# A change to a kernel

A Trainium2 kernel in raw Bass. Each change is traced through the code before it is run; then its result is given, and at the end why.

## The inputs

From the reference program:

~~~python
D_MODEL = 1024
BATCH = 1
SEQ = 256
DEPTH = 2
N_CONV_LAYERS = DEPTH // 2
N_ATTN_LAYERS = DEPTH - N_CONV_LAYERS
N_HEADS = 8
HEAD_DIM = D_MODEL // (2 * N_HEADS)
V_HEAD_DIM = 2 * HEAD_DIM
CONV_WIDTH = 31
FFN_CONV_WIDTH = 3
D_FF = ((8 * D_MODEL // 3 + 255) // 256) * 256
N_BUCKETS = 32
MAX_DISTANCE = 128
MAX_EXACT = N_BUCKETS // 2
Q_BLOCK = 128
EPS = 1e-6
N_MIXERS = 2
CHUNK = 64
RMS_EPS = 1e-6
RWKV_HEAD = 64
RWKV_HEADS = D_MODEL // RWKV_HEAD
DECAY_LORA = max(32, int(round(1.8 * D_MODEL ** 0.5 / 32)) * 32)
A_LORA = max(32, int(round(1.8 * D_MODEL ** 0.5 / 32)) * 32)
GATE_LORA = max(32, int(round(0.6 * D_MODEL ** 0.8 / 32)) * 32)
GN_EPS = 64e-5
N_SHIFT_MIX = 6
SGU_BLOCK = 128
D_SGU = D_MODEL
SGU_GROUPS = 8
SGU_GROUP_DIM = D_SGU // SGU_GROUPS
LN_EPS = 1e-5
D_FF_2 = -(-8 * D_MODEL // (3 * 256)) * 256
N_A = (DEPTH + 1) // N_MIXERS + (0 if N_MIXERS == 2 else 0)
N_B = DEPTH // N_MIXERS
_drawn_inputs = setup_inputs
def setup_inputs(seed=0):
    out = dict(first_inputs(seed))
    for name, value in second_inputs(seed + 1).items():
        if name != "x":
            out[name + "_2"] = value
    return out
def setup_inputs(seed=0):
    import zlib
    import numpy as np
    out = dict(_drawn_inputs(seed))
    spreads = {}
    factors = {'cm_b1': 2.966, 'rwkv_gn_b_2': 3.584, 'sgu_b_in_2': 4.847, 'sgu_ln_b_2': 8.0}
    for name, (base, spread) in spreads.items():
        noise = np.random.default_rng([zlib.crc32(name.encode()), seed]).standard_normal(out[name].shape)
        drawn = base * np.exp(spread * noise) if base else spread * noise
        out[name] = __import__('jax').numpy.asarray(drawn.astype(out[name].dtype))
    for name, factor in factors.items():
        out[name] = (out[name] * factor).astype(out[name].dtype)
    return out
~~~

## The kernel

This version passes the check below. Parts that the changes do not touch are left out, as marked.

~~~python
from contextlib import ExitStack
import math
import numpy as np
import concourse.bass as bass
from concourse import mybir
F32 = mybir.dt.float32
F32R = mybir.dt.float32r
ALU = mybir.AluOpType
ACT = mybir.ActivationFunctionType
AX_X = mybir.AxisListType.X
ds = bass.ds
P = 128
D = 1024
T = 256
DC = D // P
DFF = 2816
FC = DFF // P
TAPS = 31
TURNS = 288
WAVES = TURNS // 2
WT = 3
HEADS = 8
# ... lines 23 to 32 left out
SLOTS = 4
LEAD = 2
KT, KT_DOWN = DC, FC // 2
# ... lines 36 to 45 left out
START, COUNT, TILES, OWN = {}, {}, {}, {}
_at, _own = 0, {KT: 0, KT_DOWN: 0}
for _n, _c, _k in PHASES:
    START[_n], COUNT[_n], TILES[_n], OWN[_n] = _at, _c, _k, _own[_k]
# ... lines 50 to 55 left out
BESIDE_UNITS = {"conv_up": ([1, 1, 1, 1],) * 4, "conv_down": ([2, 1, 1, 0],) * 2, "ffn0_up": ([1, 0, 0, 0],) * (FC // 2),
                "ffn0_down": ([2, 1, 2, 0],) * 4, "att_v": ([1, 1, 1, 1],) * 2, "att_k": ([1, 1, 1, 0],) * 2,
                "att_q": ([1, 1, 1, 0],) * 2, "att_out": ([1, 1, 1, 0], [1, 1, 0, 0])}
LOOPED = "ffn0_up"
# ... lines 60 to 97 left out
CCOL = {}
# ... lines 99 to 143 left out
def program(nc, w8, w11, wmod, par, con, xin, relb, crow, lora_in, lora_out, sgu_ws, sgu_bs, out):
    scratch = nc.dram_tensor("rel_bias_rows", (HEADS, 384), F32, kind="Internal").ap()
    with ExitStack() as ctx:
        used = {}
        def S(name):
            if name not in used:
                used[name] = ctx.enter_context(nc.semaphore(name))
            return used[name]
# ... lines 152 to 158 left out
        UW = KT_DOWN * P
        raw = fixed("raw", [P, SLOTS, UW])
        hi_at = top[0]
        hi = fixed("hi", [P, SLOTS, UW], F32R)
        lo_at = top[0]
        lo = fixed("lo", [P, SLOTS, UW], F32R)
        X = fixed("X", [P, DC, T])
# ... lines 166 to 169 left out
        inv = fixed("inv", [P, 2, T])
# ... lines 171 to 176 left out
        small = fixed("small", [P, 32])
# ... lines 178 to 187 left out
        Y = at(0, "Y", [P, DC, T])
        SQ = at(1, "SQ", [P, DC, T])
        HT = at(1, "HT", [P, DC, T])
        OH = at(2, "OH", [P, DC, T], F32R)
        OL = at(3, "OL", [P, DC, T], F32R)
# ... lines 193 to 232 left out
        O = at(4, "O", [P, HEADS, T])
# ... lines 234 to 287 left out
        ps01, ps23, ps45 = (ctx.enter_context(nc.psum_tensor(n, [P, 1024], F32)) for n in ("ps01", "ps23", "ps45"))
        PS = [x[:, 512 * n:512 * (n + 1)] for x in (ps01, ps23, ps45) for n in range(2)]
# ... lines 290 to 299 left out
        ident, ones, heads_ones = const("ident"), const("ones"), const("heads")
        raw_landed = [S(f"raw_landed{s}") for s in range(SLOTS)]
        mod_landed = [S(f"mod_landed{s}") for s in range(EARLY_SLOTS)]
        hi_made, lo_made = S("hi_made"), S("lo_made")
        mm_done, evac_done = S("mm_done"), S("evac_done")
        mod_done = S("mod_done")
        par_landed, con_landed, x_landed = S("par_landed"), S("con_landed"), S("x_landed")
        operand_ready = S("operand_ready")
        ready_at, n = {}, 0
# ... lines 309 to 320 left out
        def spread(x):
            return SPREAD[:, x * T:(x + 1) * T]
# ... lines 323 to 350 left out
        def wait(eng, sem, value):
            if isinstance(value, int) and value <= 0:
                return
            eng.wait_ge(sem, value)
        def bodies(eng, name, body, peel_first=False, peel_last=False, peel_all=False):
            n = COUNT[name] // SLOTS
            if peel_all:
                for i in range(n):
                    body(i, i == n - 1)
                return
            a, b = int(peel_first), n - int(peel_last)
            for i in range(min(a, n)):
                body(i, i == n - 1)
            if b - a > 1:
                with eng.Fori(a, b) as i:
                    body(i, False)
            elif b - a == 1:
                body(a, a == n - 1)
            if b < n and b >= a:
                body(b, True)
        def next_tiles(name):
# ... lines 372 to 378 stand in the diff
            def add(self, ins):
                ins.then_inc(self.sem, 1)
                self.n += 1
            def sync(self, but=0):
                self.eng.wait_ge(self.sem, self.n - but)
# ... lines 384 to 387 left out
        def _(sp):
# ... lines 389 to 396 left out
            def load_unit(name, i, r):
                kt = TILES[name]
# ... lines 399 to 436 left out
            def body(name, i):
                for r in range(SLOTS):
                    if r >= LEAD or name != "conv_up" or not isinstance(i, int) or i:
                        load_unit(name, i, r)
                    if r == SLOTS - 1:
                        rides = name, i, 0
                    elif isinstance(i, int) and i == 0:
                        before = NAMES[max(NAMES.index(name) - 1, 0)]
                        rides = before, COUNT[before] // SLOTS - 1, r + 1
                    else:
                        rides = name, i - 1, r + 1
                    if name == "conv_up" and isinstance(i, int) and i == 0 and r == SLOTS - 1:
                        sp.dma_start(tables[:], con[:, CCOL["to_waves"]:NTABLES]).then_inc(S("late_landed"), 16)
                        sp.dma_start(par_sb[:, COL["ffn_dw"]:], par[:, COL["ffn_dw"]:]).then_inc(S("late_landed"), 16)
                    if rides[0] != name or r == SLOTS - 1 or not isinstance(i, int) or i:
                        load_riders(*rides)
            for name in NAMES:
# ... lines 454 to 460 left out
                else:
                    bodies(sp, name, lambda i, last: body(name, i), peel_first=True,
                           peel_all=(name in BESIDE_UNITS and name != LOOPED))
# ... lines 464 to 468 left out
        def _(pe):
            def keep_busy(n, bank, width=T):
                for _ in range(n):
                    pe.matmul(PS[bank][:, 0:width], ones, con_sb[:, 0:width], start=True, stop=True)
# ... lines 473 to 502 left out
            def between_conv_units(i, r):
# ... lines 504 to 510 left out
            def amid_conv_unit(i, r):
# ... lines 512 to 514 left out
            def filter_waves():
# ... lines 516 to 523 left out
                for c in range(DC):
                    wait(pe, S("dft_hi"), c if c >= 2 else 0)
                    for a in range(2):
                        ins = pe.matmul((ps01 if c % 2 else ps23)[:, 512 * a:512 * a + TURNS], tapsT[:, c], of_taps[:, a],
# ... lines 528 to 553 stand in the diff
                        bank = PS[r - r % 2 if down else r]
                        pe.wait_ge(lo_made, u + 1)
                        if not (fresh and isinstance(i, int) and i == 0):
                            wait(pe, evac_done, u - 3)
                        elif r == 0:
                            pe.wait_ge(evac_done, start)
                        for k in range(kt):
                            if r == 0 or (down and r == 1):
                                pe.wait_ge(S("hidden_split") if down else operand_ready, ready_at[name] + k0 + k + 1)
                            w = slice(k * P, (k + 1) * P)
                            first = k == 0 and (not down or r % 2 == 0)
                            final = k == kt - 1 and (not down or r % 2 == 1)
                            pe.matmul(bank[:, 0:T], lo[:, r, w], oh[:, k0 + k], start=first, stop=False)
                            pe.matmul(bank[:, 0:T], hi[:, r, w], ol[:, k0 + k], start=False, stop=False)
# ... lines 568 to 581 stand in the diff
                return ins
            def spread_inverse(key, x):
                pe.wait_ge(S("inverse_made"), INVERSES[key])
                for h in range(2):
                    ins = pe.matmul(SPREAD[:, x * T + h * P:x * T + (h + 1) * P], tok[:, x, 2 + h:3 + h].to_broadcast([P, P]),
                                    ident, start=True, stop=True)
                ins.then_inc(S("inverse_spread"), 1)
            def norm(n, bank):
                for c in range(DC):
                    pe.wait_ge(S("xsq_ready"), DC * n + c + 1)
                    ins = token_sums(1, SQ[:, c], c == 0, c == DC - 1)
                    if c % 2 and c < DC - 1:
                        keep_busy(1, bank)
                ins.then_inc(S("xstat_done"), 1)
            def first_layer(name, n):
                def stat(k):
                    pe.wait_ge(S("xsq_ready"), DC * n + k + 1)
                    return token_sums(1, Y[:, k], k == 0, k == DC - 1)
# ... lines 600 to 616 stand in the diff
                spread_inverse(("y", n), 0)
                keep_busy(then, 7)
# ... lines 619 to 626 left out
            filter_waves()
# ... lines 628 to 634 stand in the diff
                    pe.matmul(PS[7][0:HEADS, 0:384], small[0:32, 16:24], con_sb[0:32, CCOL["bucket"]:CCOL["bucket"] + 384],
# ... lines 636 to 653 left out
            for c in range(DC):
                pe.wait_ge(S("centred_sq"), c + 1)
                ins = pe.matmul(PS[6][:, 0:T], ones, SQ[:, c], start=(c == 0), stop=(c == DC - 1))
            ins.then_inc(S("channel_var"), 1)
            keep_busy(9, 0)
            out_layer("conv_down", OH, OL, 0, 5, bias_rows)
            norm(1, 7)
# ... lines 661 to 667 stand in the diff
            def transposes(count, src, banks, base):
                for g in range(count):
# ... lines 670 to 674 left out
            pe.wait_ge(evac_done, START["att_k"])
# ... lines 676 to 714 left out
            for c in range(HEADS):
                pe.wait_ge(S("osq_ready"), c + 1)
                w = CCOL["whole_row"] + 7 - c
                ins = pe.matmul(PS[0][0:HEADS, 0:T], con_sb[:, w:w + HEADS], SQ[:, c], start=(c == 0), stop=(c == HEADS - 1))
            ins.then_inc(S("ostat_done"), 1)
            keep_busy(4, 7)
# ... lines 721 to 734 stand in the diff
            spread_inverse(("x", 4), 1)
            keep_busy(15, 7)
# ... lines 737 to 741 left out
            def kk_sum(c):
# ... lines 743 to 751 stand in the diff
                for j in range(2):
                    pe.wait_ge(S("xs_ready"), DC * j + k + 1)
                    ins = pe.matmul(PS[j][LORA * j:LORA * (j + 1), 0:T], l1[:, k, LORA * j:LORA * (j + 1)], xs[j][:, k],
# ... lines 755 to 761 stand in the diff
                    pe.wait_ge(S("xs_ready"), 2 * DC + k + 1)
# ... lines 763 to 765 left out
            for j in range(3 * DC):
                bank = PS[5 + j % 3]
                wait(pe, S("lora2_used"), j - 2)
# ... lines 769 to 1034 left out
        def _(act):
            def weights_hi(name, i, r, kt):
                u = START[name] + 4 * i + r + LEAD
                s = (r + LEAD) % SLOTS
# ... lines 1039 to 1054 stand in the diff
                    act.wait_ge(mm_done, u + 1)
                    c = 4 * i + r
                    o = dst[:].rearrange("p c t -> p (c t)")[:, ds(T * c, T)]
                    if b is None:
                        ins = act.activation(o, PS[r][:, 0:T], func, scale=scale)
                    else:
                        ins = act.activation(o, PS[r][:, 0:T], func, bias=par_sb[:, ds(COL[b[0]] + b[1] + c, 1)])
                    ins.then_inc(evac_done, 1)
                return evacuate
            flatY, flatSQ = (x[:].rearrange("p c t -> p (c t)") for x in (Y, SQ))
            def with_square(n, down, gain, biased=False):
# ... lines 1066 to 1068 left out
                def evacuate(i, r, u):
# ... lines 1070 to 1079 left out
                    else:
                        act.activation(flatSQ[:, ds(T * c, T)], src, ACT.Square).then_inc(S("ysq_ready"), 1)
                        act.activation(flatY[:, ds(T * c, T)], src, ACT.Copy, scale=gain(c)
                                       ).then_inc(evac_done, 2 if down else 1)
# ... lines 1084 to 1088 left out
            def take_root(dst, sums, mean, e, summed, count, done):
                act.wait_ge(summed, count)
# ... lines 1091 to 1098 stand in the diff
                take_root(tok[:, 1, 0:2], token_sum[:, :, 1], 1 / D, eps, S("xstat_done"), n + 1, S("xroot_ready"))
            def residual(n):
                take_root(tok[:, 0, 0:2], token_sum[:, :, 0], 1 / D, eps, S("ystat_done"), n + 1, S("yroot_ready"))
# ... lines 1102 to 1108 stand in the diff
                if n:
# ... lines 1110 to 1120 left out
            def conv_ffn_up(name, l):
                def evacuate(i, r, u):
# ... lines 1123 to 1126 left out
                    act.wait_ge(mm_done, u + 1)
                    wait(act, S("prod_made"), pair - 1)
                    act.activation(tmp[:, kind, q], PS[r][:, 0:T], ACT.Identity, scale=flatpar[:, ds(w, 1)],
                                   bias=flatpar[:, ds(b, 1)]).then_inc(S("tap2_made"), 1)
                    if kind == 1:
# ... lines 1132 to 1138 stand in the diff
                    pair = pair0[name] + 2 * i + q
                    if r % 2:
                        if isinstance(i, int) and i == 0 and r == 1:
                            late_root(n)
# ... lines 1143 to 1149 stand in the diff
            act.wait_ge(con_landed, 16)
# ... lines 1151 to 1155 left out
            for c in range(DC):
                act.wait_ge(S("dft_summed"), SUMMED["filter", c])
                both = (ps01 if c % 2 else ps23)[:].rearrange("p (a n) -> p a n", a=2)[:, :, 0:TURNS]
# ... lines 1159 to 1177 left out
            def conv_up(i, r, u):
# ... lines 1179 to 1202 left out
            for c in range(DC):
                act.wait_ge(S("centred"), c + 1)
                act.activation(SQ[:, c], cv[:, c], ACT.Square).then_inc(S("centred_sq"), 1)
            take_root(root[:, 0], PS[6][:, 0:T], 1 / D, eps, S("channel_var"), 1, S("stage_root"))
            for c in range(DC):
                act.wait_ge(S("cv_scaled"), c + 1)
                act.activation(Y[:, c], cv[:, c], ACT.Silu, bias=col("cm_ln_b", c)).then_inc(S("cv_silu"), 1)
                act.wait_ge(S("cv_silu"), c + 1)
# ... lines 1211 to 1225 stand in the diff
            def queries_hi(i, r, u):
                if 4 * i + r:
                    query_hi(4 * i + r - 1)
            layer("att_k", queries_hi, peel_first=True)
            query_hi(DC - 1)
            act.wait_ge(evac_done, START["att_q"])
            layer("att_q", copy_out(Q, scale=-HEAD_DIM ** -0.5))
            act.wait_ge(S("lam_sum"), 1)
            act.activation(small[:, 4:6], PS[5][:, 0:2], ACT.Exp).then_inc(S("lam_exp"), 1)
            NA = 2 * HEADS
            for n in range(NA + 2):
# ... lines 1237 to 1250 left out
                if n >= 2:
# ... lines 1252 to 1255 left out
                    if m % 2:
                        act.wait_ge(S("o_copied"), m + 1)
                        act.activation(SQ[:, m // 2], O[:, m // 2], ACT.Square).then_inc(S("osq_ready"), 1)
            take_root(root[0:HEADS, 0], PS[0][0:HEADS, 0:T], 1 / P, eps[0:HEADS], S("ostat_done"), 1, S("stage_root"))
            for c in range(DC):
                act.wait_ge(S("o_normed"), c + 1)
# ... lines 1262 to 1271 stand in the diff
                    act.wait_ge(S("xt_ready"), DC * n + c + 1)
                    act.activation(dst[:, c], xt[:, c % 4], ACT.Copy).then_inc(S("xh_ready"), 1)
            mixed_hi(0, OH, range(DC))
            def keys_out(i, r, u):
                k = 4 * i + r
                act.wait_ge(mm_done, u + 1)
                wait(act, S("kk_summed"), k - 1)
                act.activation((root, inv)[k % 2][:, 0], PS[r][:, 0:T], ACT.Square, scale=col("k_k", k)
                               ).then_inc(S("kksq_ready"), 1)
# ... lines 1281 to 1287 stand in the diff
            act.wait_ge(S("lora1_done"), 2)
            act.activation(root[LORA:P, 0], PS[1][LORA:P, 0:T], ACT.Copy).then_inc(S("lora1_used"), 1)
            act.preload_act_table(ACT.Sigmoid)
            mixed_hi(2, OH, range(DC))
# ... lines 1292 to 1294 left out
            act.activation(inv[:, 0], PS[3][:, 0:T], ACT.Sigmoid).then_inc(S("lora1_used"), 1)
# ... lines 1296 to 1411 left out
            for p in range(DC // 2):
                act.wait_ge(S("yg_ready"), p + 1)
# ... lines 1414 to 1423 stand in the diff
                act.activation(dst[:, k], tmp[:, k % 4, 0], ACT.Gelu, bias=col("sgu_b_in", (DC if dst is Vs_ else 0) + k)
                               ).then_inc(evac_done, 1)
            def gating_out(i, r, u):
                k = 4 * i + r
                if k == 1:
                    late_root(6)
# ... lines 1430 to 1436 stand in the diff
                if k in (1, 2):
                    for c in range(4 * (k - 1), 4 * (k - 1) + 4):
                        act.wait_ge(S("centred"), DC + c + 1)
                        act.activation(SQ[:, c], Vs_[:, c], ACT.Square).then_inc(S("centred_sq"), 1)
# ... lines 1441 to 1451 left out
            for c in range(DC):
                act.wait_ge(S("us_ready"), c + 1)
# ... lines 1454 to 1459 stand in the diff
            residual(7)
        @block.vector
        def _(dve):
            chain = Chain(dve, S("dve_chain"))
            stt = dve.scalar_tensor_tensor
            def weights_lo(name, i, r, kt):
                u = START[name] + 4 * i + r + LEAD
                s = (r + LEAD) % SLOTS
                dve.wait_ge(hi_made, u + 1)
                dve.tensor_tensor(lo[:, s, 0:kt * P], raw[:, s, 0:kt * P], hi[:, s, 0:kt * P].bitcast(F32), ALU.subtract
                                  ).then_inc(lo_made, 1)
            def mod_unit(m, s, landed):
# ... lines 1472 to 1484 stand in the diff
                        if evacuate:
                            evacuate(i, r, start + 4 * i + r)
                        for m, s, landed in riders(name, i, r):
                            mod_unit(m, s, landed)
                if peel_all:
# ... lines 1490 to 1496 stand in the diff
            def token_inverse(x, rooted, count):
                dve.wait_ge(rooted, count)
                dve.reciprocal(tok[:, x, 2:4], tok[:, x, 0:2]).then_inc(S("inverse_made"), 1)
            def wait_spread(key):
                dve.wait_ge(S("inverse_spread"), INVERSES[key])
# ... lines 1502 to 1531 stand in the diff
                dve.wait_ge(S("oh_ready"), oh_count[0])
                stt(out=OL[:, c], in0=X[:, c], scalar=gain(c), in1=OH[:, c].bitcast(F32), op0=ALU.mult, op1=ALU.subtract
                    ).then_inc(operand_ready, 1)
# ... lines 1535 to 1628 left out
            def conv_up(i, r, u):
# ... lines 1630 to 1668 left out
            def rows_out(i, r, u):
                if 4 * i + r == 2:
                    dve.wait_ge(S("rows_done"), 1)
                    dve.tensor_tensor(xt[0:HEADS].rearrange("p a t -> p (a t)")[:, 0:384], PS[7][0:HEADS, 0:384],
                                      con_sb[0:HEADS, CCOL["future"]:CCOL["future"] + 384], ALU.add).then_inc(S("bias_rows"), 1)
            layer("conv_down", rows_out, peel_all=True)
# ... lines 1675 to 1680 stand in the diff
                dve.wait_ge(S("silu_made"), pair + 1)
                wait(dve, S("hidden_split"), pair - 1)
                dve.tensor_tensor(tmp[:, 3, q], a, b, ALU.mult).then_inc(S("prod_made"), 1)
            def conv_ffn_up(name, l):
                units0 = 2 * FC * l
                def evacuate(i, r, u):
# ... lines 1687 to 1691 left out
                    stt(out=t[:, 1:], in0=PS[r][:, 0:T - 1], scalar=par_sb[:, ds(w + 2 * FC, 1)], in1=t[:, 1:],
                        op0=ALU.mult, op1=ALU.add).then_inc(S("tap1_made"), 1)
                    dve.wait_ge(S("tap1_made"), unit + 1)
                    stt(out=t[:, 2:], in0=PS[r][:, 0:T - 2], scalar=par_sb[:, ds(w, 1)], in1=t[:, 2:],
                        op0=ALU.mult, op1=ALU.add).then_inc(evac_done, 1)
# ... lines 1697 to 1703 stand in the diff
                    if r % 2 == 0:
                        return
                    if isinstance(i, int) and i == 0 and r == 1:
                        late_inverse(n)
                    pair = pair0[name] + 2 * i + q
                    dve.wait_ge(mm_done, u + 1)
                    dve.tensor_tensor(tmp[:, 0, q], PS[r - 1][:, 0:T], inv[:, 1], ALU.mult).then_inc(S("gate_scaled"), 1)
                    dve.tensor_tensor(tmp[:, 1, q], PS[r][:, 0:T], inv[:, 1], ALU.mult).then_inc(evac_done, 2)
                    dve.wait_ge(evac_done, u + 1)
# ... lines 1713 to 1761 left out
            for n in range(NA + 1):
# ... lines 1763 to 1770 left out
                if n >= 1:
# ... lines 1772 to 1778 left out
                    stt(out=aa[:, s, 0:nk], in0=pr[:, s, 0, 0:nk], scalar=rs[:, 2 * s:2 * s + 1], in1=aa[:, s, 0:nk],
                        op0=ALU.mult, op1=ALU.add).then_inc(S("att_probs"), 1)
# ... lines 1781 to 1786 left out
            dve.reciprocal(inv[0:HEADS, 0], root[0:HEADS, 0]).then_inc(S("oinv_ready"), 1)
# ... lines 1788 to 1805 stand in the diff
                stt(out=dst, in0=XX[:, c], scalar=col("mix", DC * j + c), in1=H[:, c, 1:], op0=ALU.mult, op1=ALU.add
                    ).then_inc(sem, 1)
            def mixed_xt(j, n, c):
                wait(dve, operand_ready, ready_at["rw_k"] + DC * n + c - 3)
                mixed(xt[:, c % 4], j, c, S("xt_ready"))
            def mixed_lo(n, h, l, c):
                dve.wait_ge(S("xh_ready"), DC * n + c + 1)
                dve.tensor_tensor(l[:, c], xt[:, c % 4], h[:, c].bitcast(F32), ALU.subtract).then_inc(operand_ready, 1)
# ... lines 1814 to 1831 left out
            def low_rank_inputs(i, r, u):
# ... lines 1833 to 1836 left out
                else:
                    p = 2 * (k - 4)
                    for c in (p, p + 1):
                        mixed_xt(0, 1, c)
# ... lines 1841 to 1847 stand in the diff
                    mixed_lo(1, RH2, RL2, DC - 2 + c)
            dve.wait_ge(mm_done, START["rw_r"])
# ... lines 1850 to 1949 left out
            both = con_sb[:, CCOL["before"]:CCOL["before"] + 2 * P].unsqueeze(1).to_broadcast([P, 2, 2 * P])
# ... lines 1951 to 2038 left out
            for p in range(DC // 2 + 1):
# ... lines 2040 to 2046 left out
                if p >= 1:
                    last = slice(2 * p - 2, 2 * p)
# ... lines 2049 to 2061 left out
            def gating_out(i, r, u):
# ... lines 2063 to 2108 left out
        def _(pool):
# ... lines 2110 to 2116 stand in the diff
                def step(i, q):
# ... lines 2118 to 2124 left out
                with pool.Fori(0, FC // 2) as i:
# ... lines 2126 to 2132 stand in the diff
            split_hidden(1)
            add_up(3)
            def make_head_rows(dst):
                n = dst.shape[0]
                pool.tensor_copy(dst.rearrange("p (h i) -> p h i", h=RH),
                                 ident[0:n, 0:RH].unsqueeze(2).to_broadcast([n, RH, RN])).then_inc(S("head_rows_made"), 1)
            pool.wait_ge(operand_ready, ready_at["rw_v"] + DC)
# ... lines 2140 to 2232 left out
~~~

## The check

Each version is built for the chip and then run in the instruction-level simulator with its race detector on. The run must end, and the outputs must be finite and agree with the reference within bounds. A version can fail by a data race, a semaphore race, a deadlock, NaN or inf, wrong values, a read of memory that it has not written, or a refusal by the build. The simulator fills memory that was never written with NaN and refuses most reads of bytes that still belong to an earlier tile.

## Change 1, to the kernel above

~~~diff
--- before.py
+++ after.py
@@ -372,7 +372,7 @@
             k = NAMES.index(name) + 1
             return TILES[NAMES[k]] if k < len(NAMES) else None
         def wait_x(eng, n, c):
-            eng.wait_ge(S("x_added"), DC // 2 * n + c // 2 + 1)
+            eng.wait_ge(S("x_added"), DC * n + c + 1)
         class Chain:
             def __init__(self, eng, sem):
                 self.eng, self.sem, self.n = eng, sem, 0
@@ -528,26 +528,38 @@
                                         start=True, stop=True)
                     ins.then_inc(S("dft_summed"), 1)
                 pe.wait_ge(S("dft_hi"), DC + 1)
+            def two_units(name, oh, ol, fresh, after_chunk, beside):
+                start = START[name]
+                for r in range(2):
+                    pe.wait_ge(lo_made, start + r + 1)
+                    if not fresh:
+                        wait(pe, evac_done, start + r - 3)
+                    elif r == 0:
+                        pe.wait_ge(evac_done, start)
+                for k in range(KT):
+                    pe.wait_ge(operand_ready, ready_at[name] + k + 1)
+                    w = slice(k * P, (k + 1) * P)
+                    for r in range(2):
+                        pe.matmul(PS[r][:, 0:T], lo[:, r, w], oh[:, k], start=(k == 0), stop=False)
+                        pe.matmul(PS[r][:, 0:T], hi[:, r, w], ol[:, k], start=False, stop=False)
+                        ins = pe.matmul(PS[r][:, 0:T], hi[:, r, w], oh[:, k], start=False, stop=(k == KT - 1))
+                        if k == KT - 1:
+                            ins.then_inc(mm_done, 1)
+                    if after_chunk:
+                        after_chunk(0, k)
+                    if beside and k < KT - 1:
+                        keep_busy(1, 7, beside)
             def layer(name, oh, ol, between=None, peel_first=False, fresh=False, after_chunk=None, beside=0, amid=None,
-                      peel_all=False):
+                      peel_all=False, together=False):
                 kt, start = TILES[name], START[name]
                 down = kt == KT_DOWN
-                def two_units():
-                    for r in range(2):
-                        pe.wait_ge(lo_made, r + 1)
-                    for k in range(KT):
-                        pe.wait_ge(operand_ready, k + 1)
-                        w = slice(k * P, (k + 1) * P)
+                def body(i, last):
+                    both = together and isinstance(i, int) and i == 0
+                    if both:
+                        two_units(name, oh, ol, fresh, after_chunk, beside)
                         for r in range(2):
-                            pe.matmul(PS[r][:, 0:T], lo[:, r, w], oh[:, k], start=(k == 0), stop=False)
-                            pe.matmul(PS[r][:, 0:T], hi[:, r, w], ol[:, k], start=False, stop=False)
-                            ins = pe.matmul(PS[r][:, 0:T], hi[:, r, w], oh[:, k], start=False, stop=(k == KT - 1))
-                            if k == KT - 1:
-                                ins.then_inc(mm_done, 1)
-                def body(i, last):
-                    both = start == 0 and i == 0
-                    if both:
-                        two_units()
+                            if between and start:
+                                between(i, r)
                     for r in range(2 if both else 0, SLOTS):
                         u = start + 4 * i + r
                         k0 = kt * (r % 2) if down else 0
@@ -568,14 +580,14 @@
                             ins = pe.matmul(bank[:, 0:T], hi[:, r, w], oh[:, k0 + k], start=False, stop=final)
                             if amid and k == kt // 2 - 1:
                                 amid(i, r)
-                            if after_chunk and isinstance(i, int) and i == 0 and r < 2:
+                            if after_chunk and isinstance(i, int) and i == 0 and r < 3:
                                 after_chunk(r, k)
                             if beside and isinstance(i, int) and i == 0 and r == 0 and k < kt - 1:
                                 keep_busy(1, 7, beside)
                         ins.then_inc(mm_done, 1)
                         if between:
                             between(i, r)
-                bodies(pe, name, body, peel_first=(start == 0) or peel_first, peel_all=peel_all)
+                bodies(pe, name, body, peel_first=together or peel_first, peel_all=peel_all)
             def token_sums(x, src, first, last):
                 for h in range(2):
                     ins = pe.matmul(PS[4 + h][:, x:x + 1], src[:, h * P:(h + 1) * P], ones[:, 0:1], start=first, stop=last)
@@ -600,17 +612,28 @@
                 def after_chunk(r, k):
                     if r == 0 and k >= 2:
                         stat(k - 2)
-                    if r == 1 and k == 2:
+                    if r == 2 and k == 2:
                         spread_inverse(("x", n), 1)
                 def between(i, r):
                     if isinstance(i, int) and i == 0 and r == 0:
                         stat(DC - 2)
                         stat(DC - 1).then_inc(S("xstat_done"), 1)
-                layer(name, OH, OL, between, peel_first=True, fresh=True, after_chunk=after_chunk, beside=P)
+                layer(name, OH, OL, between, fresh=True, after_chunk=after_chunk, together=True)
             def out_layer(name, oh, ol, n, then, between=None):
-                layer(name, oh, ol, between, peel_first=between is not None)
-                pe.wait_ge(S("sq_added"), (DC - 2) * (n + 1))
-                token_sums(0, SQ[:, 0], True, False)
+                def square_sums(i, r):
+                    if between:
+                        between(i, r)
+                    if n == 0 and 4 * i + r >= 2:
+                        pe.wait_ge(S("ysq_ready"), 4 * i + r - 1)
+                        token_sums(0, SQ[:, 4 * i + r - 2], i == 0 and r == 2, False)
+                if n == 0:
+                    layer(name, oh, ol, square_sums, peel_all=True, together=True)
+                    pe.wait_ge(S("ysq_ready"), DC - 1)
+                    token_sums(0, SQ[:, DC - 2], False, False)
+                else:
+                    layer(name, oh, ol, between, together=(TILES[name] == KT))
+                    pe.wait_ge(S("sq_added"), (DC - 2) * n)
+                    token_sums(0, SQ[:, 0], True, False)
                 pe.wait_ge(S("ysq_ready"), DC * (n + 1))
                 token_sums(0, SQ[:, DC - 1], False, True).then_inc(S("ystat_done"), 1)
                 keep_busy(1, 7)
@@ -628,7 +651,7 @@
             pe.wait_ge(mod_done, 12)
             spread_inverse(("x", 0), 1)
             keep_busy(4, 7)
-            layer("conv_up", OH, OL, between_conv_units, amid=amid_conv_unit, peel_all=True)
+            layer("conv_up", OH, OL, between_conv_units, amid=amid_conv_unit, peel_all=True, together=True)
             def bias_rows(i, r):
                 if i == 0 and r == 1:
                     pe.wait_ge(S("late_landed"), 64)
@@ -661,7 +684,7 @@
             keep_busy(2, 7)
             spread_inverse(("x", 1), 1)
             keep_busy(3, 7)
-            layer("ffn0_up", OH, OL, peel_first=True, beside=P)
+            layer("ffn0_up", OH, OL, together=True)
             out_layer("ffn0_down", GH, GL, 1, 9)
             first_layer("att_v", 2)
             layer("att_k", OH, OL)
@@ -721,14 +744,14 @@
             pe.wait_ge(S("oinv_ready"), 1)
             for c in range(HEADS):
                 wait(pe, S("o_normed"), c - 2)
-                pe.matmul(PS[1 + c % 3][:, 0:T], ident[:, c:c + 1].to_broadcast([P, P]), inv[:, 0],
+                pe.matmul(PS[5 + c % 3][:, 0:T], ident[:, c:c + 1].to_broadcast([P, P]), inv[:, 0],
                           start=True, stop=True).then_inc(S("o_spread"), 1)
             out_layer("att_out", OH, OL, 2, 6)
             norm(3, 7)
             keep_busy(2, 7)
             spread_inverse(("x", 3), 1)
             keep_busy(3, 7)
-            layer("ffn1_up", OH, OL, peel_first=True, beside=P)
+            layer("ffn1_up", OH, OL, together=True)
             out_layer("ffn1_down", GH, GL, 3, 6)
             norm(4, 7)
             keep_busy(2, 7)
@@ -743,9 +766,9 @@
                 pe.wait_ge(S("kksq_ready"), c + 1)
                 half_sums(PS[4][0:RH, 0:T], (root, inv)[c % 2][:, 0], c).then_inc(S("kk_summed"), 1)
             def kk_sums(i, r):
-                if 4 * i + r:
-                    kk_sum(4 * i + r - 1)
-            layer("rw_k", OH, OL, kk_sums, peel_first=True, beside=T)
+                if 4 * i + r >= 2:
+                    kk_sum(4 * i + r - 2)
+            layer("rw_k", OH, OL, kk_sums, beside=T, together=True)
             pe.wait_ge(S("late_landed"), 96)
             pe.wait_ge(evac_done, START["rw_k"] + 6)
             for k in range(DC):
@@ -755,7 +778,8 @@
                                     start=(k == 0), stop=(k == DC - 1))
                     if k == DC - 1:
                         ins.then_inc(S("lora1_done"), 1)
-            kk_sum(DC - 1)
+            for c in (DC - 2, DC - 1):
+                kk_sum(c)
             pe.wait_ge(evac_done, START["rw_r"])
             for j in range(2):
                 for k in range(DC):
@@ -1039,16 +1063,21 @@
                 act.wait_ge(raw_landed[s], 16 * (START[name] // 4 + (r + LEAD) // SLOTS + 1) + 16 * i)
                 wait(act, mm_done, u - 3)
                 act.activation(hi[:, s, 0:kt * P], raw[:, s, 0:kt * P], ACT.Copy).then_inc(hi_made, 1)
-            def layer(name, evacuate, peel_first=False, hold=False, peel_all=False):
+            def early_weights(name, count):
+                for r in range(SLOTS, SLOTS + count):
+                    weights_hi(name, COUNT[name] // SLOTS - 1, r, KT)
+            def layer(name, evacuate, peel_first=False, hold=False, peel_all=False, made=0):
                 start, kt, nxt = START[name], TILES[name], next_tiles(name)
                 def body(i, last):
                     for r in range(SLOTS):
-                        if not (last and r >= LEAD):
+                        if isinstance(i, int) and i == 0 and r < made:
+                            pass
+                        elif not (last and r >= LEAD):
                             weights_hi(name, i, r, kt)
                         elif nxt and not hold:
                             weights_hi(name, i, r, nxt)
                         evacuate(i, r, start + 4 * i + r)
-                bodies(act, name, body, peel_first=peel_first or start == 0, peel_last=(nxt != kt or start == 0),
+                bodies(act, name, body, peel_first=peel_first or start == 0 or made > 0, peel_last=(nxt != kt or start == 0),
                        peel_all=peel_all)
             def copy_out(dst, func=ACT.Copy, b=None, scale=1.0):
                 def evacuate(i, r, u):
@@ -1091,8 +1120,8 @@
                 act.activation(dst, sums, ACT.Sqrt, scale=mean, bias=e).then_inc(done, 1)
             def scaled_hi(n, gain):
                 for c in range(0, DC, 2):
-                    wait_x(act, n - 1, c)
                     for k in (c, c + 1):
+                        wait_x(act, n - 1, k)
                         act.activation(OH[:, k], X[:, k], ACT.Copy, scale=gain(k)).then_inc(S("oh_ready"), 1)
                     act.activation(Y[:, c:c + 2], X[:, c:c + 2], ACT.Square).then_inc(S("xsq_ready"), 2)
             def late_root(n):
@@ -1102,7 +1131,7 @@
             def x_root(n):
                 for c in range(0, DC, 2):
                     if n:
-                        wait_x(act, n - 1, c)
+                        wait_x(act, n - 1, c + 1)
                     act.activation(SQ[:, c:c + 2], X[:, c:c + 2], ACT.Square).then_inc(S("xsq_ready"), 2)
                 take_root(tok[:, 1, 0:2], token_sum[:, :, 1], 1 / D, eps, S("xstat_done"), n + 1, S("xroot_ready"))
             def norm(n, shifts=()):
@@ -1132,7 +1161,7 @@
                         act.wait_ge(evac_done, u)
                         act.activation(tmp[:, 2, q], tmp[:, 0, q], ACT.Silu).then_inc(S("silu_made"), 1)
                 act.preload_act_table(ACT.Silu)
-                layer(name, evacuate, peel_first=(l == 0))
+                layer(name, evacuate, made=2)
             def glu_up(name, n):
                 def evacuate(i, r, u):
                     q = r // 2
@@ -1143,7 +1172,7 @@
                             act.preload_act_table(ACT.Silu)
                         act.wait_ge(S("gate_scaled"), pair + (1 - pair0["glu0_up"]))
                         act.activation(tmp[:, 2, q], tmp[:, 0, q], ACT.Silu).then_inc(S("silu_made"), 1)
-                layer(name, evacuate, peel_first=True)
+                layer(name, evacuate, made=2)
             act.wait_ge(S("cond_spread"), 1)
             act.activation(cond[:], ps23[:], ACT.Silu).then_inc(S("cond_ready"), 1)
             act.wait_ge(x_landed, 16)
@@ -1211,15 +1240,17 @@
                 act.activation(OH[:, c], Y[:, c], ACT.Copy).then_inc(S("oh_ready"), 1)
             layer("conv_down", with_square(0, False, own_gain(0), True))
             residual(0)
+            early_weights("conv_down", 2)
             norm(1, [(OH, 24, DC)])
             conv_ffn_up("ffn0_up", 0)
             layer("ffn0_down", with_square(1, True, own_gain(1)))
             residual(1)
+            early_weights("ffn0_down", 2)
             scaled_hi(2, lambda c: col("kv_norm_g", c))
             def values_root(i, r, u):
                 if 4 * i + r == 1:
                     late_root(2)
-            layer("att_v", values_root, peel_first=True)
+            layer("att_v", values_root, made=2)
             def query_hi(c):
                 act.wait_ge(S("ht_ready"), 2 * DC + c + 1)
                 act.activation(PH[:, c], HT[:, c], ACT.Identity, bias=mods[:, 48 + c:49 + c]).then_inc(S("oh_ready"), 1)
@@ -1262,10 +1293,12 @@
                 act.activation(OH[:, c], O[:, c], ACT.Copy).then_inc(S("oh_ready"), 1)
             layer("att_out", with_square(2, False, own_gain(2)))
             residual(2)
+            early_weights("att_out", 2)
             norm(3, [(OH, 48 + 24, 3 * DC)])
             conv_ffn_up("ffn1_up", 1)
             layer("ffn1_down", with_square(3, True, own_gain(3)))
             residual(3)
+            early_weights("ffn1_down", 2)
             norm(4)
             def mixed_hi(n, dst, chunks):
                 for c in chunks:
@@ -1281,7 +1314,7 @@
                 act.activation(K_[:, k], PS[r][:, 0:T], ACT.Copy).then_inc(evac_done, 1)
                 if k >= 4:
                     mixed_hi(1, RH2, range(2 * (k - 4), 2 * (k - 4) + 2))
-            layer("rw_k", keys_out, peel_first=True)
+            layer("rw_k", keys_out, made=2)
             act.preload_act_table(ACT.Tanh)
             act.wait_ge(S("lora1_done"), 1)
             act.activation(root[0:LORA, 0], PS[0][0:LORA, 0:T], ACT.Tanh).then_inc(S("lora1_used"), 1)
@@ -1414,10 +1447,12 @@
                 act.activation(OH[:, 2 * p:2 * p + 2], Yc[:, 2 * p:2 * p + 2], ACT.Copy).then_inc(S("oh_ready"), 2)
             layer("rw_out", with_square(4, False, par_gain("norm_g2", DC)))
             residual(4)
+            early_weights("rw_out", 2)
             scaled_hi(5, lambda c: col("norm_g2", 2 * DC + c))
             glu_up("glu0_up", 5)
             layer("glu0_down", with_square(5, True, par_gain("norm_g2", 3 * DC)))
             residual(5)
+            early_weights("glu0_down", 2)
             scaled_hi(6, lambda c: col("norm_g2", 4 * DC + c))
             def gelu_out(dst, first, k):
                 act.wait_ge(S("gelu_input"), first + k + 1)
@@ -1430,7 +1465,7 @@
                     gelu_out(Vs_, 0, 0)
                 if k:
                     gelu_out(Vs_, 0, k)
-            layer("sgu_v", gating_out, peel_first=True)
+            layer("sgu_v", gating_out, made=2)
             def gate_norm(i, r, u):
                 k = 4 * i + r
                 gelu_out(Us_, DC, k)
@@ -1454,6 +1489,7 @@
                 act.activation(OH[:, c], Us_[:, c], ACT.Copy).then_inc(S("oh_ready"), 1)
             layer("sgu_out", with_square(6, False, par_gain("norm_g2", 5 * DC)))
             residual(6)
+            early_weights("sgu_out", 2)
             scaled_hi(7, lambda c: col("norm_g2", 6 * DC + c))
             glu_up("glu1_up", 7)
             layer("glu1_down", with_square(7, True, par_gain("norm_g2", 7 * DC)))
@@ -1472,13 +1508,17 @@
                 dve.wait_ge(mod_landed[s], 16 * landed)
                 stt(out=mod_at(m, s), in0=mod_at(m, s), scalar=1.0, in1=cond[:], op0=ALU.mult, op1=ALU.mult,
                     accum_out=mod_sums[:, ds(m, 1)]).then_inc(mod_done, 1)
-            def layer(name, evacuate=None, peel_all=False, peel_first=False, hold=False, ahead=None):
+            def early_weight(name):
+                weights_lo(name, COUNT[name] // SLOTS - 1, SLOTS, KT)
+            def layer(name, evacuate=None, peel_all=False, peel_first=False, hold=False, ahead=None, made=0):
                 start, kt, nxt = START[name], TILES[name], next_tiles(name)
                 def body(i, last):
                     for r in range(SLOTS):
                         if ahead:
                             ahead(i, r)
-                        if not (last and r >= LEAD):
+                        if isinstance(i, int) and i == 0 and r < made:
+                            pass
+                        elif not (last and r >= LEAD):
                             weights_lo(name, i, r, kt)
                         elif nxt and not hold:
                             weights_lo(name, i, r, nxt)
@@ -1490,7 +1530,7 @@
                     for i in range(COUNT[name] // SLOTS):
                         body(i, i == COUNT[name] // SLOTS - 1)
                 else:
-                    bodies(dve, name, body, peel_first=peel_first, peel_last=(nxt != kt))
+                    bodies(dve, name, body, peel_first=peel_first or made > 0, peel_last=(nxt != kt))
             def invert(dst, src, rooted, count):
                 dve.wait_ge(rooted, count)
                 chain.link(dve.reciprocal(dst, src))
@@ -1502,30 +1542,36 @@
             def residual(n, next_gain=None):
                 token_inverse(0, S("yroot_ready"), n + 1)
                 wait_spread(("y", n))
-                pairs = DC // 2
-                def scale(p):
-                    dve.tensor_tensor(Y[:, 2 * p:2 * p + 2], Y[:, 2 * p:2 * p + 2],
-                                      spread(0).unsqueeze(1).to_broadcast([P, 2, T]), ALU.mult).then_inc(S("y_scaled"), 1)
-                def add(p):
-                    dve.wait_ge(S("y_scaled"), pairs * n + p + 1)
-                    dve.tensor_tensor(X[:, 2 * p:2 * p + 2], X[:, 2 * p:2 * p + 2], Y[:, 2 * p:2 * p + 2], ALU.add
-                                      ).then_inc(S("x_added"), 1)
-                def low(p):
-                    if next_gain:
-                        for c in (2 * p, 2 * p + 1):
-                            scaled_lo(c, next_gain)
-                scale(0)
-                scale(1)
-                add(0)
-                add(1)
+                def scale(c, m=2):
+                    dve.tensor_tensor(Y[:, c:c + m], Y[:, c:c + m], spread(0).unsqueeze(1).to_broadcast([P, m, T]), ALU.mult
+                                      ).then_inc(S("y_scaled"), m)
+                def add(c, m=2):
+                    dve.wait_ge(S("y_scaled"), DC * n + c + m)
+                    dve.tensor_tensor(X[:, c:c + m], X[:, c:c + m], Y[:, c:c + m], ALU.add).then_inc(S("x_added"), m)
+                if not next_gain:
+                    for c in range(0, DC, 4):
+                        scale(c)
+                        scale(c + 2)
+                        add(c)
+                        add(c + 2)
+                    return
+                scale(0, 1)
+                scale(1, 1)
+                add(0, 1)
+                add(1, 1)
                 scale(2)
-                low(0)
+                scaled_lo(0, next_gain)
                 add(2)
-                scale(3)
-                low(1)
-                add(3)
-                low(2)
-                low(3)
+                scaled_lo(1, next_gain)
+                scale(4)
+                scaled_lo(2, next_gain)
+                add(4)
+                scaled_lo(3, next_gain)
+                scale(6)
+                scaled_lo(4, next_gain)
+                add(6)
+                for c in range(5, DC):
+                    scaled_lo(c, next_gain)
             oh_count = [0]
             def scaled_lo(c, gain):
                 oh_count[0] += 1
@@ -1675,6 +1721,7 @@
             residual(0)
             modulation(32, 8, 40)
             scale_gain(1, 2 * DC)
+            early_weight("conv_down")
             norm(1, [(own_gain(ngain, 1), OH, OL, 24)])
             pair0 = {n: FC * k for k, n in enumerate(UP)}
             def product(q, pair, a, b):
@@ -1697,7 +1744,7 @@
                     if kind == 1:
                         dve.wait_ge(evac_done, u + 1)
                         product(q, pair0[name] + 2 * i + q, tmp[:, 2, q], tmp[:, 1, q])
-                layer(name, evacuate, peel_first=(l == 0))
+                layer(name, evacuate, made=1)
             def glu_up(name, n):
                 def evacuate(i, r, u):
                     q = r // 2
@@ -1788,18 +1835,20 @@
             for c in range(DC + 2):
                 if c < DC:
                     dve.wait_ge(S("o_spread"), c + 1)
-                    stt(out=O[:, c], in0=O[:, c], scalar=small[:, 0:1], in1=PS[1 + c % 3][:, 0:T], op0=ALU.mult, op1=ALU.mult
+                    stt(out=O[:, c], in0=O[:, c], scalar=small[:, 0:1], in1=PS[5 + c % 3][:, 0:T], op0=ALU.mult, op1=ALU.mult
                         ).then_inc(S("o_normed"), 1)
                 if c >= 2:
                     low_part(O, OH, OL, c - 2)
             layer("att_out", peel_all=True)
             residual(2)
+            early_weight("att_out")
             norm(3, [(own_gain(ngain, 3), OH, OL, 48 + 24)])
             next_modulation("att_out")
             gate_gain(3, 7 * DC)
             conv_ffn_up("ffn1_up", 1)
             layer("ffn1_down")
             residual(3)
+            early_weight("ffn1_down")
             token_inverse(1, S("xroot_ready"), 5)
             chain.add(dve.memset(H[:, :, 0:1], 0.0))
             def mixed(dst, j, c, sem):
@@ -1841,7 +1890,7 @@
                     if p:
                         for c in (p - 2, p - 1):
                             mixed_lo(1, RH2, RL2, c)
-            layer("rw_k", low_rank_inputs, peel_all=True)
+            layer("rw_k", low_rank_inputs, peel_all=True, made=1)
             for c in range(DC):
                 mixed(xs[2][:, c], 5, c, S("xs_ready"))
                 if c < 2:
@@ -2110,7 +2159,7 @@
             def add_up(n):
                 for c in range(1, DC - 1):
                     pool.wait_ge(S("ysq_ready"), DC * n + c + 1)
-                    wait(pool, S("sq_added"), (DC - 2) * n + c - 1)
+                    wait(pool, S("sq_added"), (DC - 2) * (n - 1) + c - 1)
                     pool.tensor_tensor(SQ[:, 0], SQ[:, 0], SQ[:, c], ALU.add).then_inc(S("sq_added"), 1)
             flatH, flatL = (x[:].rearrange("p c t -> p (c t)") for x in (GH, GL))
             def split_hidden(k):
@@ -2126,7 +2175,6 @@
                     for q in range(2):
                         step(i, q)
             pool.memset(tapsT[:], 0.0).then_inc(S("filter_zeros"), 1)
-            add_up(0)
             split_hidden(0)
             add_up(1)
             add_up(2)
~~~

### Trace

1. The hunks, in order:
- `wait_x` counts `x_added` per chunk.
- PE `two_units` becomes general: PS[0] and PS[1], with `lo_made`, `evac_done`, `operand_ready`. `layer` gains `together`, and `after_chunk` reaches r=2.
- `first_layer` moves the x spread to r=2.
- `out_layer` sums the n=0 squares on PE into PS[4], PS[5] and rebases `sq_added`.
- conv_up, ffn0_up, ffn1_up and rw_k use `together`.
- `o_spread` moves from PS[1..3] to PS[5..7].
- rw_k's `kk_sum` lags by two units, and the last two follow the lora matmuls.
- ACT gets `early_weights` and `made=2`; `scaled_hi` waits per chunk, `x_root` for c+1 before its pair.
- DVE gets `early_weight`, `made=1`, a rewritten `residual`, and PS[5+c%3] reads.
- Pool loses `add_up(0)` and rebases its wait.

2. `x_added`. `add(c, m)` increments by m, so each residual adds 1+1+2+2+2 = 8, or 4·2 = 8 without a next gain. `scaled_hi` waits 8(n-1)+k+1 before each OH, and both chunks are awaited before the Square that overwrites Y. `x_root` waits for c+1 before its pair. In `residual`, `add(4)` waits 8n+6, and scale(0), scale(1), scale(2), scale(4) have given 1+1+2+2 = 6. `scaled_lo` runs c = 0..7 in order and waits `oh_ready`, which follows `x_added`. The counts hold.

3. Early weights. With r=4, i=COUNT/4-1, the unit is next START+2, slot (4+2)%4=2, and `raw_landed[2]` is awaited at 16·(nextSTART/4+1). `mm_done` is awaited at nextSTART-1, which frees slot 2. r=5 gives slot 3 with `mm_done` nextSTART. The following layer skips r<2 on ACT, or r<1 on DVE. ACT has seven early calls (conv_down, ffn0_down, att_out, ffn1_down, rw_out, glu0_down, sgu_out) and seven `made=2` layers: ffn0_up, att_v, ffn1_up, rw_k, glu0_up, sgu_v, glu1_up. DVE pairs conv_down, att_out and ffn1_down with ffn0_up, ffn1_up and rw_k. No unit is made twice or missed.

4. `two_units`. Does PS[1] get overwritten too soon? For r=1 the wait is `evac_done` start-2, which covers unit start-3, the previous layer's last user of PS[1] unless that layer is `down`; r=0 waits start-3 for unit start-4. The fresh case waits `evac_done` start. Units 0 and 1 use slots 0 and 1, made ahead of the layer. For conv_up the waits are nonpositive and `between` is skipped by `start`, as before.

5. `first_layer`. Chunk k calls `stat(k-2)` for k=2..7, then `between(0,0)` adds stats 6 and 7 and raises `xstat_done`. ACT takes the root at r=1, and DVE inverts at r=1 in glu. PE reaches the spread in unit 2, which needs `lo_made` start+3; DVE makes that unit at r=0. There is no circular wait here.

6. conv_down sums. After index q=4i+r≥2, PE waits `ysq_ready` q-1 and reads SQ[q-2], so q=2 takes 0 and q=7 takes 5; chunks 6 and 7 follow the loop. The wait is on the evacuation of a unit two back, which ACT can deliver. PS[4] and PS[5] start once, at q=2. For n=1 Pool waits 6·0+c-1 and ends at 6, which PE awaits as 6·1. Both counts agree.

7. `o_spread`. Two units of att_out write PS[0], PS[1] as soon as operand 0 is ready, while DVE may still read spreads. With c=0,1,2,3 the spread banks are 5,6,7,5, and c=3 waits `o_normed` 1. They do not meet PS[0] or PS[1]. PS[5] is rewritten by the token sums only after the layer has had every operand, so after every `o_normed`. The move closes that suspicion.

8. rw_k, key squares. ACT writes `(root, inv)[k % 2][:, 0]` after `wait(act, S("kk_summed"), k - 1)`. PE now calls `kk_sum(4 * i + r - 2)` after unit 4i+r. For k=2 ACT needs `kk_summed` 1, which is `kk_sum(0)`, issued after unit 2. For k=7 it needs 6, which is `kk_sum(5)`, issued after unit 7. Within the layer there is neither a deadlock nor an overwrite. After the loop, chunks 6 (in `root[:, 0]`) and 7 (in `inv[:, 0]`) remain unsummed.

9. What follows the layer? PE order is now: wait `evac_done` rw_k+6, the lora matmuls with `ins.then_inc(S("lora1_done"), 1)` for j=0 then j=1 at k=7, and only then `for c in (DC - 2, DC - 1): kk_sum(c)`. ACT's printed lines after the layer are contiguous: `preload_act_table(ACT.Tanh)`, `act.wait_ge(S("lora1_done"), 1)`, `act.activation(root[0:LORA, 0], PS[0][0:LORA, 0:T], ACT.Tanh)`. Does anything hold this write until `kk_sum(6)` has read `root[:, 0]`? `kk_sum(6)` reads all of `root[:, 0]` through `half_sums`, and it sits on PE after the matmul that raises `lora1_done` to 1. ACT's last `kk_summed` wait, at k=7, is 6, covering only sums 0..5. Nothing in `lora1_done` 1 or 2 covers sum 6. The overlap is partitions 0..LORA-1, same columns; LORA matches `DECAY_LORA` = 64.

10. Comparison with the order before: `kk_sum(6)` came after unit 7, ahead of the lora matmuls. The Trainium skill's TensorE page states that matmuls complete in program order, so `lora1_done` then covered it; only `kk_sum(7)`, reading `inv`, came later. Shifting the lag to two moved the reader of `root` behind the signal. The second write, `root[LORA:P, 0]` after `lora1_done` 2, has the same gap. The Trainium skill's overview says that the engines run in parallel unless a semaphore orders them.

11. Remaining: the `inv[:, 0]` Sigmoid write follows later work; its deciding wait is left out. It changes no earlier finding.

12. Ranking: the counts, slots and bank moves close. The unordered pair is the PE read of `root[:, 0]` in `kk_sum(6)` against ACT's Tanh write into `root[0:LORA, 0]`. It exists on every schedule, since no wait joins them, and the detector should report it before any value is compared. A data race is forecast.

Verdict before the run: it fails with a data race (chance of passing: 6 in 100).

### Result

The version failed with a data race.

~~~text
RaceCondition: Single-core race (core 0)
WRITE(root_55) without proper synchronization with prior op READ(root_55) which is PE instruction #5299, but this WRITE is only synchronized with PE instructions through #5297.
Prior Instruction I-4377 :  PE Matmult wait:S[kksq_ready]>=7 out=[dt.float32@ps45_set:[[1024, 16], [1, 256]]] in=[dt.float32@root_55_set:[[512, 128], [1, 256]], dt.float32@con_sb_54_set+1413:[[1456, 128], [1, 16]]] start_tensor_calc=False stop_tensor_calc=False tile_size=(128, 32) tile_position=(0, 0)  update:S[kk_summed]++1
Current Instruction I-9282 : ACT Activation wait:S[lora1_done]>=1 out=[dt.float32@root_55_set:[[512, 64], [1, 256]]] in=[dt.float32@ps01_set:[[1024, 64], [1, 256]], 0, 1, 0] func=ActivationFunctionType.Tanh  update:S[lora1_used]++1
~~~

## Trying a fix

Steps 8 to 10 already found this fault. The prior op, PE #5299 waiting `kksq_ready` 7, is `kk_sum(6)` reading `root`; the current write is ACT's Tanh, whose `lora1_done` 1 orders it only through PE #5297. The repair puts `kk_sum(DC - 2)` before the lora matmuls and keeps `kk_sum(DC - 1)`, which reads `inv`, behind them.

~~~diff
--- before.py
+++ after.py
@@ -770,4 +770,5 @@
                     kk_sum(4 * i + r - 2)
             layer("rw_k", OH, OL, kk_sums, beside=T, together=True)
+            kk_sum(DC - 2)
             pe.wait_ge(S("late_landed"), 96)
             pe.wait_ge(evac_done, START["rw_k"] + 6)
@@ -779,6 +780,5 @@
                     if k == DC - 1:
                         ins.then_inc(S("lora1_done"), 1)
-            for c in (DC - 2, DC - 1):
-                kk_sum(c)
+            kk_sum(DC - 1)
             pe.wait_ge(evac_done, START["rw_r"])
             for j in range(2):
~~~

Both lora signals now come from matmuls behind `kk_sum(6)`, so both writes into `root` follow its read. Its wait for `kksq_ready` 7 needs only ACT's work on unit 6, so no circle arises, and the sums stay in order with the same total of `kk_summed`. The remaining risk is a later fault hidden so far: `rw_out` and `sgu_out` now write PS[1] as soon as the first operand is ready, and the earlier readers of that bank are left out. Chance of passing: 77 in 100.

The patched version passed the check.

The run confirms that the patch cures the race; the patched version was not run on a chip. It gives up the overlap of sum 6 with the lora matmuls, which now wait for its square, and the lag of two elsewhere stays. The forecast's "needs only ACT's work on unit 6" is false: in ACT's order `mixed_hi(1, ...)` for k=4 and 5 comes first, and it needs DVE's `xt_ready`. Its `PS[1]` doubt rested on left-out lines.

## Why change 1 failed

The deciding rule, from the code: a signal covers only PE work issued before it. Before the change `kk_sum(DC - 2)` ran inside the layer, ahead of the matmuls that raise `lora1_done`, and that order alone protected `root`.

A chip could be harmed (not run). Between the first `lora1_done` and `kk_sum(6)`, PE has one more matmul, the last j=1 one. Tanh can overwrite the squares before `kk_sum(6)` has read them; how likely this is stays open.

The trace in hindsight. The forecast of the trace was right, by the right cause. Step 9 decided it, with step 10 showing what the previous lag of one had protected. The recounts of steps 2, 3, 6 and 8 agree with the code: 8 `x_added` per residual, seven early ACT calls against seven `made=2` layers, and `kk_summed` 6 at k=7. Step 9's LORA of 64 was inferred from `DECAY_LORA`; the message's 64 partitions confirm it. Step 10's second write, `root[LORA:P, 0]`, had the same gap and the repair covers it too. Step 11 left the `inv[:, 0]` Sigmoid write open on left-out lines. The patched version keeps `kk_sum(DC - 1)` after the lora loop, and its pass settles that doubt only for the checker.

To carry over. When a software-pipelined reader is delayed by one more unit, list the reads that spill past the loop. For each, check that the next write of its buffer waits for a signal raised by that read or by work ordered after it. A later stage's signal that used to follow the read may no longer do so.
